# A change to a kernel

A Trainium2 kernel in Tile. Each change is traced through the code before it is run; then its result is given, and at the end why.

## The inputs

From the reference program:

~~~python
D_MODEL = 2048
BATCH = 1
SEQ = 256
DEPTH = 2
GRID_W = 64
CTX_LEN = 256
HEAD_DIM = 128
A_HEADS = D_MODEL // (2 * HEAD_DIM)
A_HALF = HEAD_DIM // 2
B_HEADS = D_MODEL // (2 * HEAD_DIM)
B_KV_HEADS = 2
B_GROUP = B_HEADS // B_KV_HEADS
WINDOW = 128
BLOCK = 128
ROPE_BASE = 10000.0
D_MIX = (A_HEADS + B_HEADS) * HEAD_DIM
Q_COLS = (A_HEADS + B_HEADS) * HEAD_DIM
KV_COLS = 2 * A_HEADS * HEAD_DIM + 2 * B_KV_HEADS * HEAD_DIM
KV_SPLITS = [A_HEADS * HEAD_DIM, 2 * A_HEADS * HEAD_DIM, 2 * A_HEADS * HEAD_DIM + B_KV_HEADS * HEAD_DIM]
IN_ATTN = Q_COLS + KV_COLS
HY_ORDER = 2
HY_EMB = 33
HY_FILTER_W = 64
HY_SHORT = 3
HY_DECAY_TARGET = 1e-2
HY_MAX_DECAY_PCT = 0.3
HY_MIN_DECAY_PCT = 1.5
D_FF = 5632
FFN_CONV = 3
EPS = 1e-6
NEG = -1e30
kernel_name = 'hybrid_diffattn_swa_hyena_dit'
~~~

The reference program's inputs, by name, type and shape:

~~~text
x: float32 [1, 256, 2048]
c: float32 [1, 2048]
ctx: float32 [1, 256, 2048]
c_ctx: float32 [2048]
ada_w: float32 [2, 2048, 12288]
ada_b: float32 [2, 12288]
norm1_g: float32 [2, 2048]
norm2_g: float32 [2, 2048]
attn_w_in: float32 [1, 2048, 4608]
attn_w_out: float32 [1, 2048, 2048]
a_q_g: float32 [1, 64]
a_k_g: float32 [1, 64]
a_lam_q1: float32 [1, 64]
a_lam_k1: float32 [1, 64]
a_lam_q2: float32 [1, 64]
a_lam_k2: float32 [1, 64]
a_sub_g: float32 [1, 128]
b_q_g: float32 [1, 128]
b_k_g: float32 [1, 128]
b_sink: float32 [1, 8]
hy_w_in: float32 [1, 2048, 6144]
hy_b_in: float32 [1, 6144]
hy_sconv_w: float32 [1, 3, 6144]
hy_sconv_b: float32 [1, 6144]
hy_f_w0: float32 [1, 33, 64]
hy_f_b0: float32 [1, 64]
hy_f_w1: float32 [1, 64, 64]
hy_f_b1: float32 [1, 64]
hy_f_w2: float32 [1, 64, 64]
hy_f_b2: float32 [1, 64]
hy_f_freq: float32 [1, 64]
hy_f_w3: float32 [1, 64, 8192]
hy_d: float32 [1, 2, 2048]
hy_w_out: float32 [1, 2048, 2048]
ffn_w_gate: float32 [2, 2048, 5632]
ffn_w_val: float32 [2, 2048, 5632]
ffn_conv_w: float32 [2, 3, 5632]
ffn_conv_b: float32 [2, 5632]
ffn_w_down: float32 [2, 5632, 2048]
~~~

## The kernel

This version passes the check below.

~~~python
import math
from collections import deque
from contextlib import ExitStack
import numpy as np
import concourse.bass as bass
import concourse.tile as tile
from concourse import mybir
from concourse.masks import make_identity
from concourse._compat import with_exitstack
F32 = mybir.dt.float32
F32R = mybir.dt.float32r
I32 = mybir.dt.int32
AF = mybir.ActivationFunctionType
ALU = mybir.AluOpType
AX = mybir.AxisListType
P = 128
D = 2048
T = 256
KT = D // P
NF = 5632
NFT = NF // P
NCH = NF // 512
GRID_W = 64
EPS = 1e-6
NEG = -1e30
QC = 2048
HEMB = 33
HW = 64
COLS = {}
def _col_layout():
    off = 0
    for name, n in (
        ("s", 2 * KT), ("ada_b", 2 * 96), ("n1", 2 * KT), ("n2", 2 * KT), ("hb", 48), ("hsw", 3 * 48),
        ("hsb", 48), ("hd", 2 * KT), ("cw", 2 * 3 * NFT), ("cb", 2 * NFT), ("subg", 1),
        ("fb", 3), ("freq", 1),
    ):
        COLS[name] = (off, n)
        off += n
    return off
NCOLS = _col_layout()
ROWS = {}
def _row_layout():
    off = 0
    for name, n in (("ga", 4 * 64), ("gb", 4 * 128), ("lam", 4 * 64), ("sink", 8)):
        ROWS[name] = (off, n)
        off += n
    return off
NROWS = _row_layout()
def _cols(v):
    v = np.asarray(v)
    return v.reshape(v.shape[:-1] + (-1, P)).transpose((v.ndim,) + tuple(range(v.ndim))).reshape(P, -1)
def _swap(g, nf):
    return g.reshape(2, 2, nf)[:, ::-1].reshape(-1)
def _twice(v):
    return np.concatenate([v, v], axis=0)
def host_layout(i):
    a = {k: np.asarray(v) for k, v in i.items()}
    def tr(x):
        return np.ascontiguousarray(x[0].T.reshape(KT, P, T).transpose(1, 0, 2))
    parts = {
        "s": np.stack([_cols(a["c"][0]), _cols(a["c_ctx"])], axis=2).reshape(P, -1),
        "ada_b": _cols(a["ada_b"]), "n1": _cols(a["norm1_g"]), "n2": _cols(a["norm2_g"]),
        "hb": _cols(a["hy_b_in"][0]), "hsw": _cols(a["hy_sconv_w"][0]), "hsb": _cols(a["hy_sconv_b"][0]),
        "hd": _cols(a["hy_d"][0]), "cw": _cols(a["ffn_conv_w"]), "cb": _cols(a["ffn_conv_b"]),
        "subg": a["a_sub_g"][0][:, None],
        "fb": _twice(np.stack([a["hy_f_b0"][0], a["hy_f_b1"][0], a["hy_f_b2"][0]], axis=1)),
        "freq": _twice(a["hy_f_freq"][0][:, None]),
    }
    cols = np.concatenate([parts[n] for n in COLS], axis=1)
    rows = np.concatenate([
        a["a_q_g"][0], _swap(a["a_q_g"][0], 16), a["a_k_g"][0], _swap(a["a_k_g"][0], 16),
        a["b_q_g"][0], _swap(a["b_q_g"][0], 32), a["b_k_g"][0], _swap(a["b_k_g"][0], 32),
        a["a_lam_q1"][0], a["a_lam_k1"][0], a["a_lam_q2"][0], a["a_lam_k2"][0], a["b_sink"][0],
    ])[None]
    out = {
        "xT": tr(a["x"]), "cT": tr(a["ctx"]), "cols": cols, "rows": rows,
        "f_w0": a["hy_f_w0"][0], "f_w12": np.concatenate([a["hy_f_w1"][0], a["hy_f_w2"][0]], axis=1),
        "f_w3": a["hy_f_w3"][0],
        "ada_w": a["ada_w"], "w_in": a["attn_w_in"][0], "w_out": a["attn_w_out"][0],
        "hw_in": a["hy_w_in"][0], "hw_out": a["hy_w_out"][0],
        "wg": a["ffn_w_gate"], "wv": a["ffn_w_val"], "wd": a["ffn_w_down"],
    }
    out.update(constants())
    return {k: np.ascontiguousarray(v) for k, v in out.items()}
def constants():
    f32 = np.float32
    L = T
    def rope(dim):
        rows = L // GRID_W
        row = np.repeat(np.arange(rows, dtype=f32), GRID_W)
        col = np.tile(np.arange(GRID_W, dtype=f32), rows)
        n_f = dim // 4
        inv = (f32(10000.0) ** (-np.arange(n_f, dtype=f32) / f32(n_f))).astype(f32)
        ang = np.stack([row[:, None] * inv, col[:, None] * inv], axis=1).astype(np.float64)
        c, s = np.cos(ang), np.sin(ang)
        cc = np.stack([c, c], axis=2).reshape(L, dim)
        ss = np.stack([-s, s], axis=2).reshape(L, dim)
        return [v.reshape(2, P, dim).transpose(1, 0, 2).reshape(P, 2 * dim) for v in (cc, ss)]
    ca, sa = rope(64)
    cb, sb = rope(128)
    q = np.arange(P)[:, None]
    k = np.arange(P)[None, :]
    mask = np.concatenate([np.where(k <= q, 0.0, NEG), np.where(q <= k, 0.0, NEG)], axis=1)
    tab = np.concatenate([ca, sa, cb, sb, mask], axis=1).astype(f32)
    n = 2 * L
    fo = np.concatenate([np.arange(0, L, 2), np.arange(1, L, 2)])[None, :]
    t = np.arange(L)[:, None]
    ph = np.pi * ((t * (2 * fo + 1)) % (2 * n)) / n
    fmat = np.concatenate([np.cos(ph), np.sin(ph)], axis=1).reshape(2, P, 512).transpose(1, 0, 2).reshape(P, 1024)
    th = np.pi * (((2 * t[:P] + 1) * (2 * fo + 1)) % (4 * n)) / (2 * n)
    pm = np.stack([np.cos(th) + np.sin(th), np.cos(th) - np.sin(th)], axis=1)
    sig = pm.reshape(P, 2, 2, P).transpose(0, 2, 1, 3).reshape(P, 4, P)
    fg = np.concatenate([fmat, sig.reshape(P, 512), sig.transpose(2, 1, 0).reshape(P, 512)], axis=1).astype(f32)
    tl = np.linspace(0.0, 1.0, L, dtype=f32)[:, None]
    bands = (HEMB - 1) // 2
    w = (f32(2.0 * math.pi) * np.arange(L, dtype=f32)[:, None] / f32(L)).astype(f32)
    fr = np.linspace(1e-4, bands - 1, bands, dtype=f32)[None, :]
    a = (fr * w).astype(f32).astype(np.float64)
    z = np.concatenate([tl, np.cos(a), -np.sin(a)], axis=-1).astype(f32)
    maxd = math.log(1e-2) / 0.3
    mind = math.log(1e-2) / 1.5
    deltas = np.linspace(mind, maxd, D, dtype=f32)
    decay = np.exp((-tl * np.abs(deltas)).astype(f32).astype(np.float64)).astype(f32)
    return {
        "k_tab": tab, "k_fg": fg, "k_z": np.ascontiguousarray(z.T),
        "k_decay": np.ascontiguousarray(decay.reshape(2, P, D).transpose(1, 0, 2)),
    }
TAB = {"ca": 0, "sa": 128, "cb": 256, "sb": 512, "mask": 768}
MAGIC = 12582912.0
C1 = 6.28125
_r2 = 2.0 * math.pi - C1
C2 = float(np.float32(np.round(_r2 * 2.0**21) / 2.0**21))
C3 = float(np.float32(2.0 * math.pi - C1 - C2))
PI_F = 3.1415925
START_RATE = 1.2
Q_RATE = 5.0
O_RATE = 4.0
KV_ADA, Q_ADA, O_ADA, F0_ADA, HY_ADA, HO_ADA, F1_ADA = 1.5, 0.6, 1.2, 0.8, 0.15, 0.5, 0.4
EV_RATE, FLY = 1.0, 6
DCS = (0, 1), (2,), (3,)
GAP = 5, 3
FILL1, FILL2 = 2.5, 0.6
F_RATE, HY_RATE, HO_RATE = 0.3, 1.2, 2.0
@with_exitstack
def trunk_kernel(ctx, tc, out, xT, cT, cols, rows, f_w0, f_w12, f_w3, ada_w, w_in, w_out, hw_in, hw_out,
                 wg, wv, wd, k_tab, k_fg, k_z, k_decay, dbg=None):
    nc = tc.nc
    dbg = dbg or {}
    V, A, PE, SP, G = nc.vector, nc.scalar, nc.tensor, nc.sync, nc.gpsimd
    NQ4, NS2, NRAW, NW, NAR = 24, 7, 6, 3, 2
    pool = ctx.enter_context(tc.tile_pool(name="pool", bufs=1))
    psum = ctx.enter_context(tc.tile_pool(name="psum", bufs=1, space=bass.MemoryType.PSUM))
    dram = ctx.enter_context(tc.tile_pool(name="dram", bufs=1, space=bass.MemoryType.DRAM))
    uid = [0]
    def nm(s):
        uid[0] += 1
        return f"{s}{uid[0]}"
    def q4(shape, dt=F32, name="q"):
        return pool.tile(shape, dt, tag="q4", bufs=NQ4, name=nm(name))
    def s2(shape, dt=F32, name="s"):
        return pool.tile(shape, dt, tag="s2", bufs=NS2, name=nm(name))
    def s1(shape, dt=F32, name="u"):
        return pool.tile(shape, dt, tag="s1", bufs=6, name=nm(name))
    def er(name):
        return pool.tile([P, 512], F32, tag="er", bufs=4, name=nm(name))
    def tiny(shape, name="t"):
        return pool.tile(shape, F32, tag="tiny", bufs=40, name=nm(name))
    def small(n):
        return pool.tile([P, n], F32, tag="small", bufs=4, name=nm("m")) if n > 8 else tiny([P, n])
    lab = ["x"]
    class Ring:
        def __init__(self, *banks):
            self.banks = banks
            self.i = 0
        def __call__(self):
            b = self.banks[self.i % len(self.banks)]
            self.i += 1
            return psum.tile([P, 512], F32, tag=f"bank{b}", bufs=1, name=nm(f"ps{b}_{lab[0]}_"))
        def four(self):
            return [self() for _ in range(4)]
    LO4, HI4 = Ring(0, 1, 2, 3), Ring(4, 5, 6, 7)
    def keep(shape, name, dt=F32):
        return pool.tile(shape, dt, tag=name, name=nm(name))
    def dump(name, tiles):
        if name in dbg:
            for g, t in enumerate(tiles):
                SP.dma_start(dbg[name][:, 4 * g:4 * g + 4], t.bitcast(F32) if t.dtype != F32 else t)
    cst = keep([P, NCOLS], "cst")
    rw = q4([P, NROWS - 8], F32, "rw")
    sink = keep([P, 8], "sink")
    ident = keep([P, P], "ident")
    ones = keep([P, P], "ones")
    adaV = keep([P, 2, 6, KT], "adaV")
    cada = keep([P, 2, KT], "cada")
    invn = keep([P, 2, KT], "invn")
    SP.dma_start(cst, cols)
    def col(name, i=0, n=1):
        o, _ = COLS[name]
        return cst[:, o + i: o + i + n]
    def row(name, i=0, n=None):
        o, m = ROWS[name]
        return rw[:, o + i: o + i + (m if n is None else n)]
    V.memset(ones, 1.0)
    make_identity(nc, ident)
    class Bg:
        def __init__(self):
            self.q = deque()
            self.credit = 0.0
        def add(self, gen, name=None):
            self.q.append((gen, name))
        def step(self, rate):
            self.credit += rate
            while self.credit >= 1.0 and self.q:
                self.credit -= 1.0
                self.one()
            if not self.q:
                self.credit = 0.0
        def one(self):
            keep_ = lab[0]
            lab[0] = self.q[0][1] or "bg"
            try:
                next(self.q[0][0])
            except StopIteration:
                self.q.popleft()
            lab[0] = keep_
        def drain(self, name=None):
            while self.q and (name is None or any(n == name for _, n in self.q)):
                self.one()
    ada_bg, bg, ev_bg = Bg(), Bg(), Bg()
    def need(*what):
        for l, j in what:
            ada_bg.drain(f"ada{l}{j}")
        flush(HI4)
    calm = [False]
    fill_bg, fill_rate = Bg(), [0.0]
    def drive(gen, rate, ada_rate=0.0):
        for _ in gen:
            ada_bg.step(0.0 if calm[0] else ada_rate)
            ev_bg.step(EV_RATE)
            fill_bg.step(fill_rate[0])
            bg.step(rate)
    def wload(src):
        raw = pool.tile([P, 2, 512], F32, tag="raw", bufs=NRAW, name=nm(f"raw_{lab[0]}_"))
        SP.dma_start(raw, src.rearrange("(k p) c -> p k c", p=P))
        return raw
    def wsplit(raw):
        hi = pool.tile([P, 2, 512], F32R, tag="whi", bufs=NW, name=nm(f"whi_{lab[0]}_"))
        lo = pool.tile([P, 2, 512], F32R, tag="wlo", bufs=NW, name=nm(f"wlo_{lab[0]}_"))
        A.copy(hi, raw)
        V.tensor_tensor(lo, raw, hi, op=ALU.subtract)
        return hi, lo
    def mm3(o, lh, ll, rh, rl, first, last, **kw):
        PE.matmul(o, lh, rh, start=first, stop=False, **kw)
        PE.matmul(o, lh, rl, start=False, stop=False, **kw)
        PE.matmul(o, ll, rh, start=False, stop=last, **kw)
    def split(hi, lo, src):
        A.copy(hi, src)
        V.tensor_tensor(lo, src, hi, op=ALU.subtract)
    def newton(y, v, n):
        t = small(n)
        V.tensor_scalar(t.bitcast(I32), v.bitcast(I32), 1, None, op0=ALU.logical_shift_right)
        V.tensor_scalar(y.bitcast(I32), t.bitcast(I32), -1, 0x5F1FFFF9, op0=ALU.mult, op1=ALU.add)
        G.tensor_tensor(t, y, y, op=ALU.mult)
        G.tensor_tensor(t, t, v, op=ALU.mult)
        G.tensor_scalar(t, t, -0.703952253, 0.703952253 * 2.38924456, op0=ALU.mult, op1=ALU.add)
        G.tensor_tensor(y, y, t, op=ALU.mult)
        G.tensor_tensor(t, y, y, op=ALU.mult)
        G.tensor_tensor(t, t, v, op=ALU.mult)
        u = small(n)
        G.tensor_scalar(u, t, 0.375, -1.25, op0=ALU.mult, op1=ALU.add)
        G.tensor_tensor(u, u, t, op=ALU.mult)
        G.tensor_scalar(u, u, 1.875, None, op0=ALU.add)
        G.tensor_tensor(y, y, u, op=ALU.mult)
    def rstd_of(accs, ps):
        pss = ps()
        n = len(accs)
        for tt in range(2):
            for i, a in enumerate(accs):
                PE.matmul(pss[:, tt: tt + 1], a[:, tt * P:(tt + 1) * P], ones[:, 0:1], start=i == 0, stop=i == n - 1)
        v = tiny([P, 2])
        V.tensor_scalar(v, pss[:, 0:2], 1.0 / D, EPS, op0=ALU.mult, op1=ALU.add)
        y = tiny([P, 2])
        newton(y, v, 2)
        pb = ps()
        dg = s2([P, T])
        for tt in range(2):
            G.tensor_scalar(dg[:, tt * P:(tt + 1) * P], ident, y[:, tt: tt + 1], None, op0=ALU.mult)
            PE.matmul(pb[:, tt * P:(tt + 1) * P], ones, dg[:, tt * P:(tt + 1) * P], start=True, stop=True)
        return pb[:, 0:T]
    def square_into(acc, x, first):
        if first:
            A.activation(acc, x, AF.Square)
        else:
            sq = s2([P, T])
            A.activation(sq, x, AF.Square)
            V.tensor_tensor(acc, acc, sq, op=ALU.add)
    class Normed:
        def __init__(self, xg, pb, gain, sh):
            self.a = (xg, pb, gain, sh)
            self.done = {}
        def get(self, g):
            if g not in self.done:
                xg, pb, gain, sh = self.a
                hi = q4([P, 4, T], F32R, "hhi")
                lo = q4([P, 4, T], F32R, "hlo")
                t = q4([P, 4, T], F32, "ht") if pb is not None else xg[g]
                for k in range(4):
                    kt = 4 * g + k
                    if pb is not None:
                        V.tensor_tensor(t[:, k], xg[g][:, k], pb, op=ALU.mult)
                    A.activation(t[:, k], t[:, k], AF.Identity, bias=sh[:, kt:kt + 1], scale=gain[:, kt:kt + 1])
                    A.copy(hi[:, k], t[:, k])
                    V.tensor_tensor(lo[:, k], t[:, k], hi[:, k], op=ALU.subtract)
                self.done[g] = (hi, lo)
            return self.done[g]
        def all(self):
            return [self.get(g) for g in range(4)]
    sl = pool.tile([P, KT, 32], F32, tag="qs", bufs=2, name="sl")
    V.memset(sl, 0.0)
    sg = small(2 * KT)
    cs2 = col("s", 0, 2 * KT)
    A.activation(sg, cs2, AF.Exp, scale=-1.0)
    V.tensor_scalar(sg, sg, 1.0, None, op0=ALU.add)
    V.reciprocal(sg, sg)
    V.tensor_tensor(sl[:, :, 0:2], sg.rearrange("p (k s) -> p k s", s=2), cs2.rearrange("p (k s) -> p k s", s=2), op=ALU.mult)
    slat = keep([P, KT], "slat")
    V.tensor_copy(slat, sl[:, :, 0])
    def ada_raw(l, j, kt, h):
        raw = pool.tile([P, 1024], F32, tag="araw", bufs=NAR, name=nm(f"araw_{lab[0]}_"))
        SP.dma_start(raw, ada_w[l, kt * P:(kt + 1) * P, j * D + h * 1024:j * D + (h + 1) * 1024])
        return raw
    def ada_gen(l, j):
        acc = []
        for h in range(2):
            a = pool.tile([P, 1024], F32, tag="aacc", bufs=3, name=nm(f"aacc_{lab[0]}_"))
            acc.append(a)
            for kt in range(KT):
                raw = ada_raw(l, j, kt, h)
                if kt == 0:
                    V.tensor_scalar(a, raw, slat[:, kt:kt + 1], None, op0=ALU.mult)
                else:
                    V.scalar_tensor_tensor(out=a, in0=raw, scalar=slat[:, kt:kt + 1], in1=a, op0=ALU.mult, op1=ALU.add)
                if kt < KT - 1 or h == 0:
                    yield
        finals.append((l, j, acc))
        if fin_tag[0]:
            flush(fin_tag[0])
    finals = []
    fin_tag = [None]
    def ada_cols(pv, ps, dsts, l, j):
        st = pool.tile([P, 512], F32, tag="adast", bufs=1, name=nm("adast"))
        A.copy(st, pv)
        pt = ps()
        for b in range(4):
            PE.transpose(pt[:, b * P:(b + 1) * P], st[:, b * P:(b + 1) * P], ident)
        for s, dst in enumerate(dsts):
            V.tensor_tensor(dst.rearrange("p (q b) -> p q b", b=4), pt.rearrange("p (b q x) -> p q b x", b=4, q=4)[:, :, :, s],
                            col("ada_b", l * 96 + j * KT, KT).rearrange("p (q b) -> p q b", b=4), op=ALU.add)
    def flush(ps):
        for l, j, acc in finals:
            pv = ps()
            for q in range(4):
                PE.matmul(pv[32 * q:32 * q + 32], ones[:, 0:32], acc[q // 2][:, (q % 2) * 512:(q % 2 + 1) * 512],
                          start=True, stop=True, tile_position=(0, 32 * q))
            ada_cols(pv, ps, [adaV[:, l, j]], l, j)
        finals.clear()
    def add_ada(l, j):
        ada_bg.add(ada_gen(l, j), f"ada{l}{j}")
    def gain_of(g, sc, name):
        a = pool.tile([P, KT], F32, tag="gain", bufs=2, name=nm(name))
        V.scalar_tensor_tensor(out=a, in0=sc, scalar=1.0, in1=g, op0=ALU.add, op1=ALU.mult)
        return a
    spec = [[dram.tile([P, 4, 512], F32, name=f"spec{o}{dc}") for dc in range(4)] for o in range(2)]
    def split_const(off, n, name):
        hi = q4([P, n], F32R, name + "h")
        lo = q4([P, n], F32R, name + "l")
        for h in range(n // 512):
            t = s2([P, 512], F32, "fgt")
            c = slice(512 * h, 512 * h + 512)
            SP.dma_start(t, k_fg[:, off + 512 * h: off + 512 * h + 512])
            split(hi[:, c], lo[:, c], t)
        return hi, lo
    ftag = [LO4]
    layers = []
    def filter_net():
        zt = s2([HEMB, T])
        SP.dma_start(zt, k_z)
        w0 = s1([HEMB, HW])
        SP.dma_start(w0, f_w0)
        w12 = s2([HW, 4 * HW])
        SP.dma_start(w12[:, 0:2 * HW], f_w12)
        A.copy(w12[:, 2 * HW:3 * HW], w12[:, HW:2 * HW])
        yield
        a = zt
        for i in range(3):
            m = P if i == 2 else HW
            p = ftag[0]()
            PE.matmul(p[:m, :T], w0 if i == 0 else w12[:, 0:HW] if i == 1 else w12[:, HW:3 * HW], a, start=True, stop=True)
            u = s2([m, T])
            V.tensor_scalar(u, p[:m, :T], col("fb", i)[:m], col("freq")[:m], op0=ALU.add, op1=ALU.mult)
            k = s2([m, T])
            V.tensor_scalar(k, u, 1.0 / (2.0 * math.pi), MAGIC, op0=ALU.mult, op1=ALU.add)
            V.tensor_scalar(k, k, MAGIC, None, op0=ALU.subtract)
            for c in (C1, C2, C3):
                V.scalar_tensor_tensor(out=u, in0=k, scalar=-c, in1=u, op0=ALU.mult, op1=ALU.add)
            V.tensor_scalar(u, u, PI_F, -PI_F, op0=ALU.min, op1=ALU.max)
            a = s2([m, T]) if i < 2 else keep([P, T], "fa")
            A.activation(a, u, AF.Sin)
            yield
        V.memset(a[HW:, 0:1], 0.0)
        am = keep([P, T], "fam")
        V.tensor_copy(am[:HW], a[:HW])
        V.tensor_scalar(am[HW:], a[HW:], -1.0, None, op0=ALU.mult)
        layers.extend((a, am))
    def filters(dcs, spare=False):
        if not dcs:
            return
        fh, fl = (t.rearrange("p (t f) -> p t f", t=2) for t in split_const(0, 1024, "f"))
        w3v = f_w3.rearrange("w (o d c) -> w o d c", o=2, d=2)
        def samples(o, dc, w3, dec, hl):
            nn = []
            for tt in range(2):
                ab = []
                for i, src in enumerate(layers):
                    p = ftag[0]()
                    PE.matmul(p, src[:, tt * P:(tt + 1) * P], w3[:, o], start=True, stop=True)
                    h = s2([P, 512], F32, "hf")
                    V.tensor_tensor(h, p, dec[:, tt], op=ALU.mult)
                    split(hl[2 * i][:, tt], hl[2 * i + 1][:, tt], h)
                    A.activation(h, h, AF.Abs)
                    ab.append(h)
                    yield
                V.tensor_tensor(ab[0], ab[0], ab[1], op=ALU.max)
                nn.append(ab[0])
            pn = ftag[0]()
            for c in range(4):
                for tt in range(2):
                    PE.matmul(pn[:, c:c + 1], nn[tt][:, c * P:(c + 1) * P], ones[:, 0:1], start=tt == 0, stop=tt == 1)
            V.reciprocal(invn[:, o, dc * 4:dc * 4 + 4], pn[:, 0:4])
        def spectra(o, dc, hl):
            for half in range(2):
                so = q4([P, 2, 512], F32, "spo")
                xh, xl = hl[2 * half], hl[2 * half + 1]
                for f in range(2):
                    p = ftag[0]()
                    for tt in range(2):
                        c = slice(half * T + f * P, half * T + (f + 1) * P)
                        mm3(p, fh[:, tt, c], fl[:, tt, c], xh[:, tt], xl[:, tt], tt == 0, tt == 1)
                    A.activation(so[:, f], p, AF.Copy, scale=1.0 / (2 * T))
                    yield
                A.dma_start(spec[o][dc][:, 2 * half:2 * half + 2], so)
        before = []
        for dc in dcs:
            if spare:
                w3 = pool.tile([P, 2, 512], F32, tag="araw", bufs=NAR, name=nm("w3"))
                dec = pool.tile([P, 2, 512], F32, tag="aacc", bufs=3, name=nm("dec"))
            else:
                w3, dec = (q4([P, 2, 512], F32, "w3") for _ in range(2))
            for d in range(2):
                SP.dma_start(w3[d * HW:(d + 1) * HW], w3v[:, :, d, dc * 512:(dc + 1) * 512])
            SP.dma_start(dec, k_decay[:, :, dc * 512:(dc + 1) * 512])
            if not spare:
                yield
            for o in range(2):
                hl = [q4([P, 2, 512], F32R, "fhl") for _ in range(4)]
                yield from samples(o, dc, w3, dec, hl)
                if spare and before:
                    yield from spectra(*before.pop())
                before.append((o, dc, hl))
        for b in before:
            yield from spectra(*b)
    def load_x(src, name):
        g = []
        for i in range(4):
            t = q4([P, 4, T], F32, name)
            SP.dma_start(t, src[:, 4 * i:4 * i + 4])
            g.append(t)
        return g
    def stream_norm(src, res):
        xg = load_x(src, "x0")
        res.extend(xg)
        yield
        acc = None
        for g in range(4):
            sq = q4([P, 4, T], F32, "sq0")
            A.activation(sq, xg[g], AF.Square)
            if acc is None:
                acc = sq
            else:
                V.tensor_tensor(acc, acc, sq, op=ALU.add)
            yield
        pb = rstd_of([acc[:, k] for k in range(4)], ST)
        for g in range(4):
            for k in range(4):
                V.tensor_tensor(xg[g][:, k], xg[g][:, k], pb, op=ALU.mult)
            yield
    tabA = q4([P, 1024], F32, "tabA")
    tabB = q4([P, 1024], F32, "tabB")
    LAM_INIT = 0.8 - 0.6 * math.exp(0.0)
    mask = keep([P, 2, P], "mask")
    nlam = keep([P, 1], "lam")
    subg = keep([P, 1], "subg")
    def tA(i, tt):
        return tabA[:, (i * 2 + tt) * 64:(i * 2 + tt) * 64 + 64]
    def tB(i, tt):
        return tabB[:, (i * 2 + tt) * P:(i * 2 + tt) * P + P]
    def attn_tables():
        SP.dma_start(rw, rows[:, 0:NROWS - 8].broadcast_to([P, NROWS - 8]))
        SP.dma_start(sink, rows[:, NROWS - 8:NROWS].broadcast_to([P, 8]))
        raw = q4([P, 1024], F32, "tabs")
        SP.dma_start(raw, k_tab[:, 0:1024])
        ga, gb = row("ga"), row("gb")
        for i in range(4):
            for tt in range(2):
                o = (TAB["sa"] if i % 2 else TAB["ca"]) + tt * 64
                V.scalar_tensor_tensor(out=tA(i, tt), in0=raw[:, o:o + 64], scalar=0.125 if i < 2 else 1.0,
                                       in1=ga[:, i * 64:(i + 1) * 64], op0=ALU.mult, op1=ALU.mult)
                o = (TAB["sb"] if i % 2 else TAB["cb"]) + tt * P
                V.scalar_tensor_tensor(out=tB(i, tt), in0=raw[:, o:o + P], scalar=P ** -0.5 if i < 2 else 1.0,
                                       in1=gb[:, i * P:(i + 1) * P], op0=ALU.mult, op1=ALU.mult)
        V.tensor_copy(mask.rearrange("p a b -> p (a b)"), raw[:, 768:1024])
        lr = row("lam")
        pr = s1([P, 2, 64])
        V.tensor_tensor(pr[:, 0], lr[:, 0:64], lr[:, 64:128], op=ALU.mult)
        V.tensor_tensor(pr[:, 1], lr[:, 128:192], lr[:, 192:256], op=ALU.mult)
        e = tiny([P, 2])
        V.tensor_reduce(e, pr, axis=AX.X, op=ALU.add)
        A.activation(e, e, AF.Exp)
        V.tensor_tensor(nlam, e[:, 1:2], e[:, 0:1], op=ALU.subtract)
        V.tensor_scalar(nlam, nlam, -LAM_INIT, None, op0=ALU.add)
        V.tensor_scalar(subg, col("subg"), 1.0 - LAM_INIT, None, op0=ALU.mult)
    ga, gb = row("ga"), row("gb")
    def group_rstd(srcs, nh, n):
        m = len(srcs)
        ss = small(m * nh)
        for b, src in enumerate(srcs):
            sq = er("sq")
            A.activation(sq[:, :nh * n], src, AF.Square)
            V.tensor_reduce(ss[:, b * nh:(b + 1) * nh], sq[:, :nh * n].rearrange("p (h n) -> p h n", n=n), axis=AX.X, op=ALU.add)
            if b % 2:
                yield
        V.tensor_scalar(ss, ss, 1.0 / n, EPS, op0=ALU.mult, op1=ALU.add)
        rs = small(m * nh)
        newton(rs, ss, m * nh)
        yield
        return [rs[:, b * nh:(b + 1) * nh] for b in range(m)]
    def rope(src, rs, nh, n, gain, cg_, sg_):
        w = nh * n
        xr = er("xr")
        x3 = xr[:, :w].rearrange("p (h n) -> p h n", n=n)
        V.tensor_tensor(x3, src.rearrange("p (h n) -> p h n", n=n), rs.unsqueeze(2).broadcast_to([P, nh, n]), op=ALU.mult)
        o = er("ro")
        o3 = o[:, :w].rearrange("p (h n) -> p h n", n=n)
        if cg_ is None:
            V.tensor_tensor(o3, x3, gain.unsqueeze(1).broadcast_to([P, nh, n]), op=ALU.mult)
            return o
        V.tensor_tensor(o3, x3, cg_.unsqueeze(1).broadcast_to([P, nh, n]), op=ALU.mult)
        nf = n // 4
        t = er("rt")
        t5 = t[:, :w].rearrange("p (h a b f) -> p h a b f", a=2, b=2, f=nf)
        x5 = xr[:, :w].rearrange("p (h a b f) -> p h a b f", a=2, b=2, f=nf)
        s4 = sg_.rearrange("p (a b f) -> p a b f", a=2, b=2)
        for b in range(2):
            for a_ in range(2):
                V.tensor_tensor(t5[:, :, a_, b], x5[:, :, a_, 1 - b],
                                s4[:, a_, b].unsqueeze(1).broadcast_to([P, nh, nf]), op=ALU.mult)
        V.tensor_tensor(o[:, :w], o[:, :w], t[:, :w], op=ALU.add)
        return o
    def in_proj(c0, banks, with_ctx):
        for hf in range(8):
            wh, wl = wsplit(wload(w_in[hf * 256:(hf + 1) * 256, c0:c0 + 512]))
            for k2 in range(2):
                kt = hf * 2 + k2
                for b in range(len(banks)):
                    sh, sl_ = (hN if b < 2 else cN).get(kt // 4)
                    t = slice((b % 2) * P, (b % 2 + 1) * P)
                    mm3(banks[b], sh[:, kt % 4, t], sl_[:, kt % 4, t], wh[:, k2], wl[:, k2], kt == 0, kt == KT - 1)
            yield
    KTa = [q4([P, 2, 512], F32, "KTa") for _ in range(4)]
    KTb = q4([P, 2, 512], F32, "KTb")
    Va = [q4([P, 1024], F32, "Va") for _ in range(4)]
    Vb = q4([P, 4, 256], F32, "Vb")
    def transposes(ps, o, n):
        p = ps()
        for i in range(n):
            PE.transpose(p[:, i * P:(i + 1) * P], o[:, i * P:(i + 1) * P], ident)
        return p[:, 0:n * P].rearrange("p (n t) -> p n t", t=P)
    def evac_kv(kind, banks, ring, grp):
        if kind == "k":
            rs = yield from group_rstd(banks, 8, 64)
        elif kind == "kv":
            rs = yield from group_rstd([b[:, 0:256] for b in banks], 2, P)
        for b in range(4):
            lat = b < 2
            kt = b + 2 if lat else b - 2
            ko = kt * P
            if kind == "k":
                o = rope(banks[b], rs[b], 8, 64, ga[:, 128:192], tA(2, b) if lat else None, tA(3, b) if lat else None)
                yield
                p = transposes(ring, o, 4)
                for i in range(2):
                    A.copy(KTa[2 * grp + i][:, :, ko:ko + P], p[:, 2 * i:2 * i + 2])
            elif kind == "v":
                A.copy(Va[kt][:, grp * 512:(grp + 1) * 512], banks[b])
            else:
                o = rope(banks[b][:, 0:256], rs[b], 2, P, gb[:, 256:384], tB(2, b) if lat else None, tB(3, b) if lat else None)
                yield
                A.copy(Vb[:, kt], banks[b][:, 256:512])
                A.copy(KTb[:, :, ko:ko + P], transposes(ring, o, 2))
            yield
    oT, left, seen, raw8, ss8 = {}, {}, {}, {}, {}
    US, UT = Ring(2, 3, 4, 5), Ring(6, 7)
    units = deque()
    def attn_unit(h, qt, qT, grp):
        is_a = h < 8
        q_ = slice(qt * P, (qt + 1) * P)
        if is_a:
            nm_ = tiny([P, 2])
            su = tiny([P, 2])
            r = tiny([P, 2])
            pr = []
            ss_ = [US() for _ in range(2)]
            for m in range(2):
                PE.matmul(ss_[m], qT[64 * m:64 * m + 64, h % 4, q_], KTa[h // 2][64 * m:64 * m + 64, h % 2], start=True, stop=True)
            for m in range(2):
                s = ss_[m]
                V.tensor_reduce(nm_[:, m:m + 1], s, axis=AX.X, op=ALU.max, negate=True)
                p_ = s2([P, 512], F32, "pa")
                A.activation(p_, s, AF.Exp, bias=nm_[:, m:m + 1], accum_out=su[:, m:m + 1])
                pr.append(p_)
            V.reciprocal(r, su)
            cc = tiny([P, 1])
            V.tensor_scalar(cc, su[:, 0:1], nlam, r[:, 1:2], op0=ALU.mult, op1=ALU.mult)
            V.scalar_tensor_tensor(out=pr[0], in0=pr[1], scalar=cc, in1=pr[0], op0=ALU.mult, op1=ALU.add)
            pw = pr[0]
        else:
            hb = h - 8
            s = US()
            PE.matmul(s, qT[:, h % 4, q_], KTb[:, hb // 4], start=True, stop=True)
            ob = slice(256 + (1 - qt) * P, 256 + (2 - qt) * P)
            V.tensor_tensor(s[:, ob], s[:, ob], mask[:, qt], op=ALU.add)
            mx = tiny([P, 1])
            V.tensor_reduce(mx, s, axis=AX.X, op=ALU.max)
            nm_ = tiny([P, 1])
            sk = sink[:, hb:hb + 1]
            V.tensor_scalar(nm_, mx, sk, -1.0, op0=ALU.max, op1=ALU.mult)
            su = tiny([P, 2])
            pw = s2([P, 512], F32, "pb")
            A.activation(pw, s, AF.Exp, bias=nm_, accum_out=su[:, 0:1])
            A.activation(su[:, 1:2], sk, AF.Exp, bias=nm_)
            r = tiny([P, 1])
            V.tensor_tensor(r, su[:, 0:1], su[:, 1:2], op=ALU.add)
            V.reciprocal(r, r)
        yield
        pt = transposes(UT, pw, 4)
        wT = s2([P, 512], F32, "wT")
        A.copy(wT.rearrange("p (n t) -> p n t", t=P), pt)
        yield
        o = UT()
        for kt in range(4):
            v = Va[kt][:, h * P:(h + 1) * P] if is_a else Vb[:, kt, (h - 8) // 4 * P:(h - 8) // 4 * P + P]
            PE.matmul(o[:, 0:P], wT[:, kt * P:(kt + 1) * P], v, start=kt == 0, stop=kt == 3)
        n = len(seen.setdefault(grp, []))
        seen[grp].append((h % 4, qt))
        if n == 0:
            raw8[grp] = q4([P, 8, P], F32, "on")
            ss8[grp] = tiny([P, 8])
        on = raw8[grp][:, n]
        A.activation(on, o[:, 0:P], AF.Copy, scale=r[:, 0:1])
        if is_a:
            A.activation(o[:, P:2 * P], on, AF.Square, accum_out=ss8[grp][:, n:n + 1])
        yield
        if n < 7:
            return
        on, ss = raw8[grp], ss8[grp]
        if is_a:
            V.tensor_scalar(ss, ss, 1.0 / P, EPS, op0=ALU.mult, op1=ALU.add)
            rs = tiny([P, 8])
            newton(rs, ss, 8)
            yield
            V.tensor_tensor(on, on, rs.unsqueeze(2).broadcast_to([P, 8, P]), op=ALU.mult)
            yield
        oT[grp] = q4([P, 4, T], F32, "oT")
        for hp in range(2):
            p = UT()
            for i in range(4):
                hh, qq = seen[grp][4 * hp + i]
                PE.transpose(p[:, i * P:(i + 1) * P], on[:, 4 * hp + i], ident)
            A.activation(oT[grp][:, 2 * hp:2 * hp + 2], p.rearrange("p (h t) -> p h t", h=2), AF.Copy, scale=subg if is_a else 1.0)
            yield
        left[grp] = 0
    def attn_pipe():
        fly = deque()
        while True:
            if units and len(fly) < FLY:
                fly.append(attn_unit(*units.popleft()))
            if not fly:
                if not sum(left.values()) and len(left) == 4:
                    return
                yield
            for g in list(fly):
                if next(g, StopIteration) is StopIteration:
                    fly.remove(g)
                else:
                    yield
    sel = keep([P, 2], "sel")
    V.tensor_tensor(sel, ident[:, 0:2], ident[:, 32:34], op=ALU.add)
    V.tensor_tensor(sel, sel, ident[:, 64:66], op=ALU.add)
    V.tensor_tensor(sel, sel, ident[:, 96:98], op=ALU.add)
    AD, ST = Ring(4, 5), Ring(0, 1, 2, 3)
    ftag[0] = Ring(6, 7)
    g0, gc0 = (pool.tile([P, KT], F32, tag="gain", bufs=2, name=nm("g")) for _ in range(2))
    def ada_block(g):
        gs = slice(4 * g, 4 * g + 4)
        for j in (1, 0):
            lab[0] = f"ada{j}{g}"
            pv = AD()
            for i in range(0, 8, 2):
                raws = [wload(ada_w[0, (i + n) * 256:(i + n + 1) * 256, j * D + g * 512:j * D + (g + 1) * 512]) for n in range(2)]
                for q in range(4):
                    PE.matmul(pv[32 * q:32 * q + 32], sl[:, 2 * i + q], raws[q // 2][:, q % 2],
                              start=i == 0, stop=i == 6, tile_position=(0, 32 * q))
                yield
            st = pool.tile([P, 512], F32, tag="adast", bufs=1, name=nm("adast"))
            A.copy(st, pv)
            pt = AD()
            for b in range(4):
                PE.matmul(pt[:, 2 * b:2 * b + 2], st[:, b * P:(b + 1) * P], sel, start=True, stop=True)
            for s, dst in enumerate((adaV[:, 0, j, gs], cada[:, j, gs])):
                V.tensor_tensor(dst, pt[:, 0:8].rearrange("p (b s) -> p b s", s=2)[:, :, s], col("ada_b", j * KT + 4 * g, 4), op=ALU.add)
            if j == 1:
                for a, sc in ((g0, adaV[:, 0, 1, gs]), (gc0, cada[:, 1, gs])):
                    V.scalar_tensor_tensor(out=a[:, gs], in0=sc, scalar=1.0, in1=col("n1", 4 * g, 4), op0=ALU.add, op1=ALU.mult)
    bg.add(filter_net(), "filters")
    bg.add(filters(DCS[0], True), "filters")
    norm_bg = Bg()
    xg, cg = [], []
    norm_bg.add(stream_norm(xT, xg), "nx")
    norm_bg.add(stream_norm(cT, cg), "nc")
    hN = Normed(xg, None, g0, adaV[:, 0, 0])
    cN = Normed(cg, None, gc0, cada[:, 0])
    KV0 = QC
    kvs = (("kv", KV0 + 2048, 0), ("k", KV0, 0), ("k", KV0 + 512, 1), ("v", KV0 + 1024, 0), ("v", KV0 + 1536, 1))
    bg.one()
    norm_bg.one()
    first = None
    for g in range(4):
        for i, _ in enumerate(ada_block(g)):
            bg.step(START_RATE)
            norm_bg.step(2.5)
            if g and i in (4, 7):
                lab[0] = "kv0"
                next(first)
        if not g:
            norm_bg.drain()
            banks = LO4.four()
            first = in_proj(kvs[0][1], banks, True)
        hN.get(g)
        cN.get(g)
    lab[0] = "kv0"
    for _ in range(3):
        bg.step(1.0)
    for _ in first:
        bg.step(4.0)
    bg.drain()
    if "adaV" in dbg:
        SP.dma_start(dbg["adaV"], adaV[:, 0, 0:2])
    for l, j in ((0, 2), (0, 3), (0, 4), (0, 5), (1, 0), (1, 1), (1, 2), (1, 3), (1, 4), (1, 5)):
        add_ada(l, j)
    attn_tables()
    bg.add(evac_kv(kvs[0][0], banks, LO4, kvs[0][2]), "evkv0")
    for c, (kind, c0, grp) in enumerate(kvs):
        if c == 0:
            continue
        lab[0] = f"kv{c}"
        ring = LO4 if c % 2 == 0 else HI4
        flush(ring)
        banks = ring.four()
        drive(in_proj(c0, banks, True), 1.0, KV_ADA)
        bg.drain()
        bg.add(evac_kv(kind, banks, ring, grp), f"evkv{c}")
    dump("h0", [hN.get(g)[0] for g in range(4)])
    if "invn" in dbg:
        SP.dma_start(dbg["invn"], invn)
    def evac_q(kind, srcs, grp):
        og = grp + (0 if kind == "a" else 2)
        n = 64 if kind == "a" else P
        rs = yield from group_rstd(srcs, 512 // n, n)
        tab = tA if kind == "a" else tB
        for b in range(2):
            o = rope(srcs[b], rs[b], 512 // n, n, None, tab(0, b), tab(1, b))
            yield
            if b == 0:
                qT = q4([P, 4, T], F32, "qT")
            A.copy(qT[:, :, b * P:(b + 1) * P], transposes(UT, o, 4))
            yield
        left[og] = 8
        for i in range(4):
            for qt in range(2):
                units.append((og * 4 + i, qt, qT, og))
    QM = Ring(0, 1)
    fin_tag[0] = HI4
    for c, (kind, c0, grp) in enumerate((("a", 0, 0), ("a", 512, 1), ("b", 1024, 0), ("b", 1536, 1))):
        lab[0] = f"q{c}"
        banks = [QM() for _ in range(2)]
        drive(in_proj(c0, banks, False), Q_RATE, Q_ADA)
        srcs = []
        for b in banks:
            t = pool.tile([P, 512], F32, tag="qs", bufs=2, name=nm("qs"))
            A.copy(t, b)
            srcs.append(t)
        ev_bg.add(evac_q(kind, srcs, grp), f"evq{c}")
        if c == 0:
            bg.add(attn_pipe(), "attn")
    def proj_out(w, passes, xsplit, gate, xs, accs, hook=lambda left: None):
        acc = pool.tile([P, T], F32, tag="sqacc", bufs=2, name=nm("sqacc"))
        accs.append(acc)
        def evac(final, half, banks, ct):
            g = half * 8 + ct
            xt = xs[g // 4][:, g % 4]
            V.scalar_tensor_tensor(out=xt, in0=banks[ct // 2][:, (ct % 2) * T:(ct % 2 + 1) * T], scalar=gate[:, g:g + 1], in1=xt, op0=ALU.mult, op1=ALU.add)
            if final:
                square_into(acc, xt, g == 0)
        def mm(banks, ct, wh, wl, k2, xh, xl, k, first, last):
            c = ct % 4
            mm3(banks[ct // 2][:, (ct % 2) * T:(ct % 2 + 1) * T], wh[:, k2, c * P:(c + 1) * P], wl[:, k2, c * P:(c + 1) * P],
                xh[:, k], xl[:, k], first, last, skip_group_check=True)
        for p, (order, rings) in enumerate(passes):
            final = p == len(passes) - 1
            n = len(order)
            for half in range(2):
                lab[0] = f"proj{p}{half}"
                ring, fin_tag[0] = rings[half]
                flush(fin_tag[0])
                banks = ring.four()
                for i, kg in enumerate(order):
                    calm[0] = final and half == 1 and i == n - 1
                    if final and half == 1:
                        hook(n - 1 - i)
                    xh, xl = xsplit(kg)
                    src = lambda sub, j: w[kg * 512 + sub * 256:kg * 512 + (sub + 1) * 256, half * 1024 + j * 512:half * 1024 + (j + 1) * 512]
                    if i < n - 1:
                        for sub in range(2):
                            for j in range(2):
                                wh, wl = wsplit(wload(src(sub, j)))
                                for k2 in range(2):
                                    k = sub * 2 + k2
                                    for c in range(4):
                                        ct = j * 4 + c
                                        mm(banks, ct, wh, wl, k2, xh, xl, k, i == 0 and k == 0 and ct % 2 == 0, False)
                                yield
                    else:
                        for j in range(2):
                            ws = [wsplit(wload(src(sub, j))) for sub in range(2)]
                            for c in range(4):
                                ct = j * 4 + c
                                for k in range(4):
                                    mm(banks, ct, *ws[k // 2], k % 2, xh, xl, k, n == 1 and k == 0 and ct % 2 == 0, k == 3)
                                if c % 2:
                                    evac(final, half, banks, ct - 1)
                                    evac(final, half, banks, ct)
                                    yield
    def ffn(l, hN, xs, accs, hook=lambda left: None):
        prod = [None] * NCH
        def evac(ch, banks):
            for c in range(4):
                ft = ch * 4 + c
                g, v = banks[c][:, 0:T], banks[c][:, T:2 * T]
                cw = lambda k: col("cw", (l * 3 + k) * NFT + ft)
                t = s2([P, T], F32, "fg")
                A.activation(t, g, AF.Identity, bias=col("cb", l * NFT + ft), scale=cw(1))
                V.scalar_tensor_tensor(out=t[:, 1:], in0=g[:, :T - 1], scalar=cw(0), in1=t[:, 1:], op0=ALU.mult, op1=ALU.add)
                V.scalar_tensor_tensor(out=t[:, :T - 1], in0=g[:, 1:], scalar=cw(2), in1=t[:, :T - 1], op0=ALU.mult, op1=ALU.add)
                A.activation(t, t, AF.Gelu_apprx_tanh)
                V.tensor_tensor(prod[ch][:, c], t, v, op=ALU.mult)
                yield
        for ch in range(NCH):
            lab[0] = f"ffn{l}.{ch}"
            ring = HI4 if ch % 2 == 0 else LO4
            flush(ring)
            fin_tag[0] = None
            banks = ring.four()
            cc = slice(ch * 512, (ch + 1) * 512)
            for hf in range(8):
                calm[0] = ch == 0 and hf < 2
                hh, hl = hN.get(hf // 2)
                rr = slice(hf * 256, (hf + 1) * 256)
                for i, w in enumerate((wg, wv)):
                    wh, wl = wsplit(wload(w[l, rr, cc]))
                    for k2 in range(2):
                        kt = hf * 2 + k2
                        for c in range(4):
                            mm3(banks[c][:, i * T:(i + 1) * T], wh[:, k2, c * P:(c + 1) * P], wl[:, k2, c * P:(c + 1) * P],
                                hh[:, kt % 4], hl[:, kt % 4], kt == 0 and i == 0, kt == KT - 1, skip_group_check=True)
                    yield
            bg.drain()
            prod[ch] = q4([P, 4, T], F32, "prod")
            bg.add(evac(ch, banks), f"evf{ch}")
        def xsplit(kg):
            if kg == NCH - 1:
                bg.drain()
            hi = q4([P, 4, T], F32R, "ph")
            lo = q4([P, 4, T], F32R, "pl")
            split(hi, lo, prod[kg])
            return hi, lo
        yield from proj_out(wd[l], [(list(range(NCH)), ((LO4, HI4), (HI4, LO4)))], xsplit, adaV[:, l, 5], xs, accs, hook)
    OUT_PASSES = [([0, 1, 2], ((LO4, HI4), (LO4, HI4))), ([3], ((LO4, HI4), (HI4, LO4)))]
    xs = load_x(xT, "xs")
    accs = []
    lab[0] = "out"
    US.banks, US.i = (4, 5), 0
    osp = {}
    def o_split(kg):
        while kg not in left:
            ev_bg.one()
        while left[kg]:
            bg.one()
        if kg not in osp:
            hi = q4([P, 4, T], F32R, "oh")
            lo = q4([P, 4, T], F32R, "ol")
            split(hi, lo, oT[kg])
            osp[kg] = (hi, lo)
        return osp[kg]
    def fill(dcs, at, rate):
        def hook(left):
            if left == at:
                ftag[0] = LO4
                fill_bg.add(filters(dcs), "fill")
                fill_bg.one()
                fill_rate[0] = rate
        return hook
    def fill_steps(n):
        fill_rate[0] = 0.0
        for _ in range(n):
            if fill_bg.q:
                fill_bg.one()
    drive(proj_out(w_out, OUT_PASSES, o_split, adaV[:, 0, 2], xs, accs, fill(DCS[1], 0, FILL1)), O_RATE, O_ADA)
    dump("oT", [oT[g] for g in range(4)])
    dump("x1", xs)
    need((0, 2), (0, 3), (0, 4))
    g2 = gain_of(col("n2", 0, KT), adaV[:, 0, 4], "g2")
    fill_steps(GAP[0])
    with tc.high_priority():
        hN = Normed(xs, rstd_of(accs, LO4), g2, adaV[:, 0, 3])
    fill_steps(GAP[1])
    with tc.high_priority():
        hN.get(0)
    fill_rate[0] = 1.0
    accs = []
    drive(ffn(0, hN, xs, accs, fill(DCS[2], 4, FILL2)), F_RATE, F0_ADA)
    dump("x2", xs)
    need((1, 0), (1, 1))
    fin_tag[0] = HI4
    g1 = gain_of(col("n1", KT, KT), adaV[:, 1, 1], "g1")
    fill_steps(GAP[0])
    with tc.high_priority():
        hN = Normed(xs, rstd_of(accs, LO4), g1, adaV[:, 1, 0])
    fill_steps(GAP[1])
    with tc.high_priority():
        hN.all()
    fill_steps(40)
    xsp = dram.tile([P, KT, T], F32, name="xsp")
    for g in range(4):
        SP.dma_start(xsp[:, 4 * g:4 * g + 4], xs[g])
    dh, dl = split_const(1024, 512, "d")
    ih, il = split_const(1536, 512, "i")
    zb = keep([P, 48], "zb")
    V.tensor_tensor(zb, col("hb", 0, 48), col("hsw", 48, 48), op=ALU.mult)
    V.tensor_tensor(zb, zb, col("hsb", 0, 48), op=ALU.add)
    zs = {}
    def hy_proj(dc, part):
        lab[0] = f"hy{dc}{part}"
        banks = [LO4() for _ in range(2)]
        c0 = part * D + dc * 512
        for hf in range(8):
            wh, wl = wsplit(wload(hw_in[hf * 256:(hf + 1) * 256, c0:c0 + 512]))
            hh, hl = hN.get(hf // 2)
            for k2 in range(2):
                kt = hf * 2 + k2
                for c in range(4):
                    mm3(banks[c // 2][:, (c % 2) * T:(c % 2 + 1) * T], wh[:, k2, c * P:(c + 1) * P], wl[:, k2, c * P:(c + 1) * P],
                        hh[:, kt % 4], hl[:, kt % 4], kt == 0 and c % 2 == 0, kt == KT - 1, skip_group_check=True)
            yield
        z = q4([P, 4, T], F32, f"z{part}")
        zs[dc, part] = z
        for c in range(4):
            ct = part * KT + dc * 4 + c
            u = s2([P, T], F32, "hu")
            b = banks[c // 2][:, (c % 2) * T:(c % 2 + 1) * T]
            sw = lambda k: col("hsw", k * 48 + ct)
            A.activation(u, b, AF.Identity, bias=col("hb", ct))
            A.activation(z[:, c], b, AF.Identity, bias=zb[:, ct:ct + 1], scale=sw(1))
            V.scalar_tensor_tensor(out=z[:, c, 1:], in0=u[:, :T - 1], scalar=sw(0), in1=z[:, c, 1:], op0=ALU.mult, op1=ALU.add)
            V.scalar_tensor_tensor(out=z[:, c, :T - 1], in0=u[:, 1:], scalar=sw(2), in1=z[:, c, :T - 1], op0=ALU.mult, op1=ALU.add)
    def hy_conv(dc, o, u, gate):
        sp = [q4([P, 2, 512], F32, "sp") for _ in range(2)]
        for i in range(2):
            SP.dma_start(sp[i], spec[o][dc][:, 2 * i:2 * i + 2])
        vh = q4([P, 2, 512], F32R, "vh")
        vl = q4([P, 2, 512], F32R, "vl")
        for i, op in enumerate((ALU.add, ALU.subtract)):
            e = s2([P, 4, P], F32, "fold")
            V.tensor_tensor(e, u[:, :, 0:P], u[:, :, T - 1:P - 1:-1], op=op)
            p = HI4()
            for c in range(4):
                PE.transpose(p[:, c * P:(c + 1) * P], e[:, c], ident)
            split(vh[:, i], vl[:, i], p)
            yield
        ys = []
        for f in range(2):
            ps = [HI4(), HI4()]
            for i in range(2):
                c = slice((2 * f + i) * P, (2 * f + i + 1) * P)
                mm3(ps[i], dh[:, c], dl[:, c], vh[:, (f + i) % 2], vl[:, (f + i) % 2], True, True)
            yield
            yh = q4([P, 2, 512], F32R, "yh")
            yl = q4([P, 2, 512], F32R, "yl")
            for i in range(2):
                m1 = s2([P, 512], F32, "m1")
                m2 = s2([P, 512], F32, "m2")
                V.tensor_tensor(m1, ps[i], sp[0][:, f], op=ALU.mult)
                V.tensor_tensor(m2, ps[1 - i], sp[1][:, f], op=ALU.mult)
                V.tensor_tensor(m1, m1, m2, op=ALU.subtract if i else ALU.add)
                split(yh[:, i], yl[:, i], m1)
                yield
            ys.append((yh, yl))
        eo = []
        for s in range(2):
            p = HI4()
            for f in range(2):
                i = (f + s) % 2
                c = slice((2 * f + i) * P, (2 * f + i + 1) * P)
                mm3(p, ih[:, c], il[:, c], ys[f][0][:, i], ys[f][1][:, i], f == 0, f == 1)
            if s == 0:
                e = s2([P, 512], F32, "ye")
                A.copy(e, p)
            eo.append(p)
            yield
        yt = []
        for op in (ALU.add, ALU.subtract):
            st = s2([P, 512], F32, "yt")
            V.tensor_tensor(st, e, eo[1], op=op)
            yt.append(st)
        yield
        pt = []
        for st in yt:
            p = HI4()
            for c in range(4):
                PE.transpose(p[:, c * P:(c + 1) * P], st[:, c * P:(c + 1) * P], ident)
            pt.append(p)
        yield
        for c in range(4):
            ct = dc * 4 + c
            t = s2([P, T], F32, "gt")
            A.activation(t, u[:, c], AF.Copy, scale=col("hd", o * KT + ct))
            for p, th in zip(pt, (t[:, 0:P], t[:, T - 1:P - 1:-1])):
                V.scalar_tensor_tensor(out=th, in0=p[:, c * P:(c + 1) * P], scalar=invn[:, o, ct:ct + 1], in1=th, op0=ALU.mult, op1=ALU.add)
            V.tensor_tensor(gate[:, c], t, gate[:, c], op=ALU.mult)
            if c % 2:
                yield
    def convs(dc):
        yield from hy_conv(dc, 0, zs[dc, 0], zs[dc, 1])
        yield from hy_conv(dc, 1, zs[dc, 1], zs[dc, 2])
    for dc in range(4):
        for part in range(3):
            drive(hy_proj(dc, part), HY_RATE, HY_ADA)
        bg.drain()
        if dc == 0 and "zv" in dbg:
            SP.dma_start(dbg["zv"], zs[0, 0])
        bg.add(convs(dc), f"conv{dc}")
    h2s = {}
    def h2split(kg):
        if kg == 3:
            bg.drain()
        if kg not in h2s:
            hi = q4([P, 4, T], F32R, "h2h")
            lo = q4([P, 4, T], F32R, "h2l")
            split(hi, lo, zs[kg, 2])
            h2s[kg] = (hi, lo)
        return h2s[kg]
    xs = []
    for g in range(4):
        t = q4([P, 4, T], F32, "xs")
        SP.dma_start(t, xsp[:, 4 * g:4 * g + 4])
        xs.append(t)
    accs = []
    need((1, 2))
    drive(proj_out(hw_out, OUT_PASSES, h2split, adaV[:, 1, 2], xs, accs), HO_RATE, HO_ADA)
    dump("h2", [zs[g, 2] for g in range(4)])
    dump("x3", xs)
    need((1, 3), (1, 4))
    g2 = gain_of(col("n2", KT, KT), adaV[:, 1, 4], "g2b")
    hN = Normed(xs, rstd_of(accs, LO4), g2, adaV[:, 1, 3])
    drive(ffn(1, hN, xs, []), F_RATE, F1_ADA)
    for g in range(4):
        SP.dma_start(out[:, 4 * g:4 * g + 4], xs[g])
_INS = ["xT", "cT", "cols", "rows", "f_w0", "f_w12", "f_w3", "ada_w", "w_in", "w_out", "hw_in", "hw_out",
        "wg", "wv", "wd", "k_tab", "k_fg", "k_z", "k_decay"]
def kernel(**inputs):
    import concourse.bacc as _bacc
    from concourse.bass_utils import run_bass_kernel_spmd as _run
    arrays = host_layout(inputs)
    nc = _bacc.Bacc("TRN2", target_bir_lowering=False, num_devices=1)
    aps = {n: nc.dram_tensor(n, arrays[n].shape, mybir.dt.from_np(arrays[n].dtype), kind="ExternalInput").ap() for n in _INS}
    o = nc.dram_tensor("out", (P, KT, T), F32, kind="ExternalOutput").ap()
    with tile.TileContext(nc) as tc:
        trunk_kernel(tc, o, **aps)
    r = _run(nc, [{n: arrays[n] for n in _INS}], core_ids=[0])
    y = np.asarray(r.results[0]["out"])
    return np.ascontiguousarray(y.transpose(1, 0, 2).reshape(D, T).T).reshape(1, T, D)
~~~

## The check

Each version is built for the chip and then run in the instruction-level simulator with its race detector on. The run must end, and the outputs must be finite and agree with the reference within bounds. A version can fail by a data race, a semaphore race, a deadlock, NaN or inf, wrong values, a read of memory that it has not written, or a refusal by the build. The simulator fills memory that was never written with NaN and refuses most reads of bytes that still belong to an earlier tile. Tile gives a tile its slot at its first write; tiles of one tag take their slots in the order in which the code first writes them, while other ready work may be reordered; a deadlock over slots is found when the kernel is built.

## Change 1, to the kernel above

~~~diff
--- before.py
+++ after.py
@@ -1,6 +1,6 @@
 import math
 from collections import deque
-from contextlib import ExitStack
+from contextlib import ExitStack, nullcontext
 import numpy as np
 import concourse.bass as bass
 import concourse.tile as tile
@@ -138,7 +138,7 @@
 KV_ADA, Q_ADA, O_ADA, F0_ADA, HY_ADA, HO_ADA, F1_ADA = 1.5, 0.6, 1.2, 0.8, 0.15, 0.5, 0.4
 EV_RATE, FLY = 1.0, 6
 DCS = (0, 1), (2,), (3,)
-GAP = 5, 3
+GAP = 1, 7
 FILL1, FILL2 = 2.5, 0.6
 F_RATE, HY_RATE, HO_RATE = 0.3, 1.2, 2.0
 @with_exitstack
@@ -284,7 +284,7 @@
         pb = ps()
         dg = s2([P, T])
         for tt in range(2):
-            G.tensor_scalar(dg[:, tt * P:(tt + 1) * P], ident, y[:, tt: tt + 1], None, op0=ALU.mult)
+            A.activation(dg[:, tt * P:(tt + 1) * P], ident, AF.Copy, scale=y[:, tt: tt + 1])
             PE.matmul(pb[:, tt * P:(tt + 1) * P], ones, dg[:, tt * P:(tt + 1) * P], start=True, stop=True)
         return pb[:, 0:T]
     def square_into(acc, x, first):
@@ -857,8 +857,9 @@
                                 for k in range(4):
                                     mm(banks, ct, *ws[k // 2], k % 2, xh, xl, k, n == 1 and k == 0 and ct % 2 == 0, k == 3)
                                 if c % 2:
-                                    evac(final, half, banks, ct - 1)
-                                    evac(final, half, banks, ct)
+                                    with tc.high_priority() if final else nullcontext():
+                                        evac(final, half, banks, ct - 1)
+                                        evac(final, half, banks, ct)
                                     yield
     def ffn(l, hN, xs, accs, hook=lambda left: None):
         prod = [None] * NCH
~~~

### Trace

1. The diff, hunk by hunk.
 - Import: adds `nullcontext`.
 - `GAP = 5, 3` becomes `1, 7`: the number of `fill_bg` generator steps before and after the two `Normed(xs, rstd_of(...))` builds. It touches tag q4 and PSUM Ring `LO4` through `ftag[0]`.
 - `rstd_of`: the diagonal `dg` (tag s2) is written by ScalarE `activation(Copy, scale=y[:, tt])` in place of a GpSimd `tensor_scalar`.
 - `proj_out`: the final pass's two `evac` calls run under `tc.high_priority()`; it touches `xs`, `acc` (sqacc), s2 `sq`, and the banks.

2. Import and names. `nullcontext()` is a valid context manager, and `with tc.high_priority() if final else nullcontext():` parses as a conditional expression. `tc.high_priority()` is already used as a context manager in the kernel. Closed.

3. The `dg` activation. Input `ident` is [P,P] fp32 in SBUF; output is an SBUF fp32 half of [P,256]; scale is a [P,1] fp32 column of `y`. Is a Copy with a pointer scale accepted? `A.activation(on, o[:, 0:P], AF.Copy, scale=r[:, 0:1])` and `scale=subg` already use that form. The value is ident·y, the same diagonal with zeros elsewhere; finite y gives exact results. `y` comes from GpSimd's last `tensor_tensor(y, y, u)`; Tile tracks that as a dependency across engines. Accuracy: Copy is a budget-1 function, and the affine is one fp32 FMA.

4. Does ScalarE queue order make a cycle? `rstd_of` is called in `stream_norm` (twice, ring `ST`), before the ffn's and the hyena. The activation waits on `newton`, which waits on `pss`, which waits on acc squares done earlier. PE's `pb` matmul then waits on it. No producer of y needs a later ScalarE instruction. Tile orders the streams from dependencies, so the activation is placed once its inputs are scheduled. No cycle.

5. GAP. Does `fill_steps(GAP[0])` with 1 rather than 5 move a tile request across another so that slots lock? The sum is 8 both ways, so `filters` reaches the same place after `GAP[1]`. In between stands `rstd_of(accs, LO4)`: two LO4 banks, tiny tiles, one s2 `dg`, and `pb` held until `hN.get` reads it.

6. LO4 rotation for the seven steps. First gap: out-projection's `fill(DCS[1], 0, FILL1)` hook sets `ftag[0] = LO4`. Each `samples` step takes one bank; four yields per `samples`, then a `pn` bank with the first spectrum; `spectra` takes one per step. After `rstd_of` takes pss and pb, seven steps take seven to eight banks, cycling the 4-bank ring and returning to the bank of `pb`. But `pb` is lazily read by `hN.get(0..3)`, issued after `fill_steps(GAP[1])`!

7. Is that fatal? `pb` is bank b; `pss` is b−1. Three further LO4 requests use the other banks, the fourth requests `pb`'s bank. Under GAP 3, three steps allocate three banks (more only if a step includes `pn`), so `pb` stayed live. With seven, the fourth request makes a new tile in the bank `pb` holds, while `V.tensor_tensor(t[:, k], xg[g][:, k], pb, op=ALU.mult)` is written later in the code. Tile's release of `pb` depends on all its accessors, including those in `hN.get(0)` after the gap, and even `hN.get(1..3)` inside ffn.

8. Can the gap contain fewer than four allocations? In the first gap the fill runs one `fill_bg.one()` at the hook, then `fill_step(2.5)` per drive yield. Hook at `left == at == 0` with final and half 1: order is `[3]`, so one group, with two yields in the last branch: 5 steps. So 6 before `fill_steps`. Step 1 ends at the yield after w3/dec; steps 2–5 are samples o=0; step 6 runs pn and the first sample of o=1. GAP[0]=1: step 7. Then seven: step 8, 9 (samples), 10 (`pn`, reciprocal, then spectra's first matmul), 11, 12, 13, 14 (spectra). Banks: 8:1, 9:1, 10:2, 11–14:4, eight in all. Previously 7–11 came first, and 12–14 used exactly three banks: GAP 5,3 fits the ring precisely.

9. How does it show? The fourth LO4 request (step 10) waits for `pb`'s release, which needs `hN.get` reads. Those reads are issued later in code, yet ready work may be reordered, so the scheduler can perform them first unless they depend on the fill. `hN.get(0)` takes q4 slots hi, lo, t, first written in code order after the fill's `so` (q4, steps 11–14 write two). `so` for step 11 is written from `p`; q4 grants follow first-write order, so hhi's slot waits behind `so`'s first write, whose matmul waits for `pb`'s release, which waits for the reads that write `t` (q4). This closes the cycle.

10. High-priority evac. Priority does not drop dependencies; `sq` s2 tiles and `evac` order within code stay the same, `acc` still accumulates in g order. Banks are read after k == 3 stops. No fault.

11. Weighing: the legal activation and the priority change close. The longer second gap makes `pb`'s bank be claimed by fill before its readers, while those readers' q4 tile follows fill's `so`. A slot deadlock at build is forecast.

Verdict before the run: it deadlocks (chance of passing: 6 in 100).

### Result

The version deadlocked.

~~~text
DeadlockException: Deadlock detected!
Tile whi_ffn0.0_1315_6189 (needed by I-6191, InstTensorCopy from kernel.py::249) is waiting for a slot of tag 'whi' of pool 'pool' (bufs=3); all of that tag's slots are held by whi_ffn0.0_1306_6099, whi_ffn0.0_1309_6129, whi_ffn0.0_1312_6159.
Tile raw_ffn0.0_1342_6417 (needed by I-6418, InstDMACopy from kernel.py::244) is waiting for a slot of tag 'raw' of pool 'pool' (bufs=6); all of that tag's slots are held by raw_ffn0.0_1314_6187, raw_ffn0.0_1320_6236, raw_ffn0.0_1324_6269, raw_ffn0.0_1328_6302, raw_ffn0.0_1332_6335, raw_ffn0.0_1338_6384.
Tile ps0_fill_1296_6057 (needed by I-6058, InstMatmult from kernel.py::253) is waiting for a slot of tag 'bank0' of pool 'psum' (bufs=1); all of that tag's slots are held by ps0_proj11_1289_6023.
Tile aacc_ada10_1569_8182 (needed by I-8185, InstTensorScalarPtr from kernel.py::340) is waiting for a slot of tag 'aacc' of pool 'pool' (bufs=3); all of that tag's slots are held by aacc_ada05_1205_5594, aacc_ada05_1391_6795, aacc_ada10_1479_7485.
Tile araw_ada10_1578_8249 (needed by I-8250, InstDMACopy from kernel.py::330) is waiting for a slot of tag 'araw' of pool 'pool' (bufs=2); all of that tag's slots are held by araw_ada10_1570_8183, araw_ada10_1574_8216.
If the tiles on a line above must be live at the same time, raise bufs= for their tag or give some of them another tag.
  line 1107, in kernel: with tile.TileContext(nc) as tc:
~~~

## Trying a fix

Steps 7 and 9 hold the fault. In uid order `pb` is `ps0_proj11_1289_6023`; after `GAP[0]` = 1, `spectra` takes banks 1, 2 and 3, then requests bank 0 again as `ps0_fill_1296_6057`. One repair leaves at most three such requests before `hN.get`.

~~~diff
--- before.py
+++ after.py
@@ -139,5 +139,5 @@
 EV_RATE, FLY = 1.0, 6
 DCS = (0, 1), (2,), (3,)
-GAP = 1, 7
+GAP = 3, 5
 FILL1, FILL2 = 2.5, 0.6
 F_RATE, HY_RATE, HO_RATE = 0.3, 1.2, 2.0
~~~

Eleven fill steps precede the first gap, and step 17 is the last to take a bank. Three more before `rstd_of` leave steps 15 to 17, hence banks 1, 2 and 3, never that of `pb`. The second gap starts one step later at the earliest count and leaves at most two. The second gap still does more than before. A remaining risk is the early `evac` calls, not yet proven by a complete run. Chance of passing: 84 in 100.

The patched version passed the check.

The pass confirms that the build completes with no more than three bank requests between `rstd_of` and `hN.get`; the patched version was not run on a chip. The try's "banks 1, 2 and 3" are the failed build's numbers: with two more requests ahead of `rstd_of`, `pb` moves to bank 2, and steps 15 to 17 take banks 3, 0 and 1. `GAP = 3, 5` removes the cycle at the first `fill_steps(GAP[1])`, which is the one the message shows. At the second place it leaves two requests. The run shows no cycle there: under change 1 the fourth request there would be step 17's, whose `so` was already first written at step 16. It gives up two of the four steps that the change moved behind the norm. The ScalarE `dg` write and the high-priority `evac` passed along with it, but neither was tested alone.

## Why change 1 failed

The deciding rule is the check's first-write order per tag, joined with `bufs=1` per bank in the code: a ring request that comes round to a tile still to be read waits for its readers, and those readers cannot go first when their own q4 tile stands behind the requester's and the requester's is not yet first written. Before the change, `GAP = 5, 3` let fill take only one LO4 bank after the first `rstd_of`, so `pb` was never reclaimed early. The q4 link is not shown by the message; it follows from the order of the code.

On a chip. The build stops while the instructions are being ordered, so no program exists and nothing reaches a chip.

The trace in hindsight. Step 9 decided it: `pb`'s bank is claimed by fill, whose `so` stands ahead of the readers' q4 tiles. Its "fourth LO4 request (step 10)" is step 16, and the blocked `so` is that step's, not "step 11".

Step 8 is false: "two yields" is four, "5 steps" is ten, "6 before" is 11, and "eight in all" is five. Its "step 7" for `GAP[0]` is step 12, and the steps it numbers 8 to 14 begin at 13; the generator ends at 18.
Step 8's "exactly three banks" for `GAP` 5, 3 is false: only step 17 requests a bank after the first `rstd_of`, so one. Step 7's "three steps allocate three banks" has the same error.
Step 6's "seven to eight banks" is five, and its `pn` bank comes with the first spectrum only for o=1; for o=0 it comes with the first sample of o=1.

The patched version keeps the ScalarE `dg` write and the high-priority `evac`, and its pass agrees with steps 3, 4 and 10.

To carry over. When a change moves background steps across a tile whose readers are written later, count the ring requests up to those readers with the generator's actual yield count. Then check whether the request that returns to that bank feeds the first write of a tile standing ahead of the readers' own tiles in a shared tag.
